# A change to a kernel

A Trainium2 kernel in Tile for eight cores. Each change is traced through the code before it is run; then its result is given, and at the end why.

## The inputs

From the reference program:

~~~python
D_MODEL = 1024
BATCH = 1
SEQ = 256
DEPTH = 1
CTX_LEN = 256
GRID_W = 64
N_MOD = 6
EPS = 1e-6
A_HEADS = 8
A_HEAD_DIM = 128
A_WIDTH = A_HEADS * A_HEAD_DIM
A_CHUNK = 64
B_GROUPS = 8
B_GROUP_DIM = 128
B_WIDTH = B_GROUPS * B_GROUP_DIM
B_CHUNK = 128
B_ROWS_PER_CHUNK = B_CHUNK // GRID_W
N_EXPERTS = 32
TOP_K = 4
D_EXPERT = 1024
SWIGLU_LIMIT = 7.0
SWIGLU_ALPHA = 1.702
MOE_BLOCK = 256
SPLITS = (A_WIDTH, A_WIDTH, A_WIDTH, A_WIDTH, A_WIDTH, B_WIDTH, B_WIDTH, D_MODEL, D_MODEL)
IN_WIDTH = 5 * A_WIDTH + 2 * B_WIDTH + 2 * D_MODEL
kernel_name = "hybrid_hgrn2_chunkmlp_moe_dit_block"
_drawn_inputs = setup_float32
def setup_float32(seed: int = 0) -> dict:
    key = jax.random.key(0)
    ks = jax.random.split(key, 24)
    nrm = lambda k, shape, s: s * jax.random.normal(k, shape, jnp.float32)
    L, E, F = DEPTH, N_EXPERTS, D_EXPERT
    return {
        'x': nrm(ks[0], (BATCH, SEQ, D_MODEL), 1.0),
        'c': nrm(ks[1], (BATCH, D_MODEL), 1.0),
        'ctx': nrm(ks[2], (BATCH, CTX_LEN, D_MODEL), 1.0),
        'c_ctx': nrm(ks[3], (D_MODEL,), 1.0),
        'norm1_g': 1.0 + nrm(ks[4], (L, D_MODEL), 0.02),
        'norm2_g': 1.0 + nrm(ks[5], (L, D_MODEL), 0.02),
        'w_mod': nrm(ks[6], (L, D_MODEL, N_MOD * D_MODEL), 0.5 * D_MODEL ** -0.5),
        'b_mod': nrm(ks[7], (L, N_MOD * D_MODEL), 0.02),
        'w_in': nrm(ks[8], (L, D_MODEL, IN_WIDTH), D_MODEL ** -0.5),
        'lb_fwd': nrm(ks[9], (L + 1, A_WIDTH), 0.1),
        'lb_bwd': nrm(ks[10], (L + 1, A_WIDTH), 0.1),
        'gnorm_g': 1.0 + nrm(ks[11], (L, A_HEAD_DIM), 0.02),
        'w_s': nrm(ks[12], (L, B_GROUPS, B_CHUNK, B_CHUNK), B_CHUNK ** -0.5),
        'b_s': nrm(ks[13], (L, B_GROUPS, B_CHUNK), 0.02),
        'w_branch_a': nrm(ks[14], (L, A_WIDTH, D_MODEL), A_WIDTH ** -0.5),
        'w_branch_b': nrm(ks[15], (L, B_WIDTH, D_MODEL), B_WIDTH ** -0.5),
        'w_out': nrm(ks[16], (L, D_MODEL, D_MODEL), D_MODEL ** -0.5),
        'w_router': nrm(ks[17], (L, D_MODEL, E), D_MODEL ** -0.5),
        'b_router': nrm(ks[18], (L, E), 0.01),
        'w1': nrm(ks[19], (L, E, D_MODEL, 2 * F), D_MODEL ** -0.5),
        'b1': nrm(ks[20], (L, E, 2 * F), 0.02),
        'w2': nrm(ks[21], (L, E, F, D_MODEL), F ** -0.5),
        'b2': nrm(ks[22], (L, E, D_MODEL), 0.02),
        'final_g': 1.0 + nrm(ks[23], (D_MODEL,), 0.02),
    }
def setup_float32(seed=0):
    import zlib
    import numpy as np
    out = dict(_drawn_inputs(seed))
    spreads = {}
    factors = {'ctx': 8.0,
     'c_ctx': 8.0,
     'norm1_g': 7.722,
     'norm2_g': 15.235,
     'lb_fwd': 8.0,
     'lb_bwd': 8.0,
     'gnorm_g': 8.0,
     'b_s': 8.0,
     'b_router': 38.012,
     'b1': 30.936,
     'b2': 64.0,
     'final_g': 8.121}
    for name, (base, spread) in spreads.items():
        noise = np.random.default_rng([zlib.crc32(name.encode()), seed]).standard_normal(out[name].shape)
        drawn = base * np.exp(spread * noise) if base else spread * noise
        out[name] = __import__('jax').numpy.asarray(drawn.astype(out[name].dtype))
    for name, factor in factors.items():
        out[name] = (out[name] * factor).astype(out[name].dtype)
    return out
def setup_inputs():
    return {k: jnp.asarray(v).astype(jnp.bfloat16) for k, v in setup_float32(0).items()}
~~~

## The kernel

This version passes the check below. Parts that the changes do not touch are left out, as marked.

~~~python
from concourse import mybir
import concourse.bass as bass
from concourse.kernels.custom_comms.mesh import (
    tile_mesh_einops_device,
)
BF = mybir.dt.bfloat16
F32 = mybir.dt.float32
I32 = mybir.dt.int32
U32 = mybir.dt.uint32
A = mybir.ActivationFunctionType
OP = mybir.AluOpType
AX = mybir.AxisListType
GROUPS = [list(range(8))]
C8 = ("core_a", "core_b", "hbm")
EPS = 1e-6
CAP = 64
DED = 12
NB = (7, 2, 3)
def input_shard_spec():
    return {
        "w_mod": (None, None, C8),
        "b_mod": (None, C8),
# ... lines 23 to 35 left out
def kernel(tc, ins, outs):
    nc = tc.nc
    V, S, T, G, SY = nc.vector, nc.scalar, nc.tensor, nc.gpsimd, nc.sync
    out = outs[0]
    SYNC = mybir.DependencyInfo(mybir.DependencyClass.Sync, mybir.DependencyReason.DATA)
    def gather(dst, src, pat, stream=None):
        tile_mesh_einops_device(tc, dst, src, repeat=pat, replica_groups=GROUPS, stream=stream)
    def rsq(dst, src, eps):
        G.tensor_scalar(dst, src, eps, None, OP.add)
        return G.tensor_tensor(dst, dst, negh[:, 0:dst.shape[1]], OP.pow)
    pid_v = nc.vector.partition_id()
    pid_sp = nc.sync.partition_id()
    with tc.sbuf_pool(name="const", bufs=1) as cp, tc.sbuf_pool(name="wt", bufs=DED) as wp, tc.sbuf_pool(name="early", bufs=1) as pe:
        xg = cp.tile([128, 8, 194], F32, name="xg")
        with tc.sbuf_pool(name="ph1", bufs=1) as p1, tc.psum_pool(name="ps1", bufs=7) as pp1:
            def bank(dt=F32, shape=(128, 512), name="bk"):
                return pp1.tile(list(shape), dt, name=name, tag="bk")
            xt = pe.tile([128, 4, 1024], BF, name="xt", tag="E2")
            SY.dma_start(out=xt[:, 0:2], in_=ins["x"][0].rearrange("(t p) d -> p t d", p=128))
            rows = p1.tile([16, 128], BF, name="rows")
# ... lines 56 to 58 left out
            wm = pe.tile([128, 8, 768], BF, name="wm", tag="E1")
# ... lines 60 to 62 left out
            bm = p1.tile([6, 128], BF, name="bm")
            rowb = p1.tile([21, 128], BF, name="rowb")
# ... lines 65 to 67 left out
            wr = p1.tile([128, 32], BF, name="wr")
            SY.dma_start(out=wr[:], in_=ins["w_router"][0])
            wi = pe.tile([128, 9, 8, 128], BF, name="wi", tag="E4")
            winv = ins["w_in"][0].rearrange("(k p) (s h c) -> p k s h c", p=128, s=9, h=8)
            ORDER = [6, 5, 2, 3, 0, 1, 4, 7, 8]
# ... lines 73 to 76 left out
            ws = p1.tile([128, 128], BF, name="ws")
            late += [SY.dma_start(out=ws[:], in_=ins["w_s"][0, 0])]
            bsr = p1.tile([1, 128], BF, name="bsr")
            late += [SY.dma_start(out=bsr[:], in_=ins["b_s"][0])]
            wbb = p1.tile([128, 8, 128], BF, name="wbb")
            late += [SY.dma_start(out=wbb[:], in_=ins["w_branch_b"][0].rearrange("(k p) c -> p k c", p=128))]
            wba = p1.tile([128, 8, 128], BF, name="wba")
            late += [SY.dma_start(out=wba[:], in_=ins["w_branch_a"][0].rearrange("(k p) c -> p k c", p=128))]
            xs = p1.tile([128, 2, 128], BF, name="xs")
            late += [SY.dma_start(out=xs[:], in_=ins["x"][0].rearrange("(t p) (h c) -> p t h c", p=128, h=8)[:, :, bass.ds(pid_sp, 1), :].rearrange("p t o c -> p t (o c)"))]
            wo = p1.tile([128, 8, 128], BF, name="wo")
            late += [SY.dma_start(out=wo[:], in_=ins["w_out"][0].rearrange("(k p) c -> p k c", p=128))]
            brt = cp.tile([128, 32], BF, name="brt")
            late += [SY.dma_start(out=brt[:], in_=ins["b_router"][:, :].broadcast_to([128, 32]))]
            b1t = cp.tile([4, 2048], BF, name="b1t")
            late += [SY.dma_start(out=b1t[:], in_=ins["b1"][0])]
            b2t = cp.tile([4, 1024], BF, name="b2t")
            late += [SY.dma_start(out=b2t[:], in_=ins["b2"][0])]
            fgr = cp.tile([128, 256], BF, name="fgr")
            late += [SY.dma_start(out=fgr[:], in_=ins["final_g"].rearrange("(q n) -> q n", q=4).unsqueeze(0).broadcast_to([32, 4, 256]))]
            pieces = {}
            def after(dma, *prods):
                for p in prods:
                    tc.add_manual_dep(dma.ins, p.ins.name, SYNC, reason="exchange first")
            def load(n, tile=None, prods=()):
                e, j = n // 12, n % 12
                if tile is None:
                    tile = wp.tile([128, 2048], BF, name="wt", tag="wt")[:]
                if j < 8:
                    i = SY.dma_start(out=tile, in_=ins["w1"][0, e].rearrange("(k p) f -> p k f", p=128)[:, j])
                else:
                    m = j - 8
                    i = SY.dma_start(out=tile.rearrange("p (a f) -> p a f", a=8), in_=ins["w2"][0, e].rearrange("(k p) f -> p k f", p=128)[:, :, 256 * m:256 * m + 256])
                after(i, *prods)
                pieces[e, j] = tile
            nxt = 0
            idb = cp.tile([128, 128], BF, name="idb")
            V.memset(idb[:], 1.0)
            G.affine_select(out=idb[:], in_=idb[:], pattern=[[-1, 128]], compare_op=OP.is_equal, fill=0.0, base=0, channel_multiplier=1)
            idf = p1.tile([128, 128], F32, name="idf")
            V.memset(idf[:], 1.0)
            G.affine_select(out=idf[:], in_=idf[:], pattern=[[-1, 128]], compare_op=OP.is_equal, fill=0.0, base=0, channel_multiplier=1)
            onesb = cp.tile([128, 128], BF, name="onesb")
            V.memset(onesb[:], 1.0)
            onesm = cp.tile([128, 128], BF, name="onesm")
            V.memset(onesm[:], 1.0 / 128)
            negh = cp.tile([128, 2], F32, name="negh")
            V.memset(negh[:], -0.5)
            epst = cp.tile([128, 1], F32, name="epst")
            V.memset(epst[:], EPS)
            onesf = cp.tile([128, 128], F32, name="onesf")
            V.memset(onesf[:], 1.0)
            sel6 = p1.tile([6, 6, 2, 2], BF, name="sel6")
# ... lines 130 to 132 left out
            mF = p1.tile([128, 64], I32, name="mF")
            mB = p1.tile([128, 64], I32, name="mB")
# ... lines 135 to 139 left out
            with tc.manual_schedule(engines={mybir.EngineType.Activation, mybir.EngineType.PE, mybir.EngineType.DVE}):
                S.preload_act_table_set("sigmoid_and_others")
                S.dma_start(out=bm[:], in_=ins["b_mod"][0].rearrange("(k p) -> k p", p=128))
                S.dma_start(out=rowb[0:8, :], in_=ins["norm1_g"][0].rearrange("(k p) -> k p", p=128))
                S.dma_start(out=rowb[8:16, :], in_=ins["norm2_g"][0].rearrange("(k p) -> k p", p=128))
                pr = bank(BF, (128, 16), "pr")
                T.transpose(pr[:], rows[:], idb[0:16, 0:16])
                ssq = p1.tile([128, 4], F32, name="ssq")
                rs1 = p1.tile([128, 4], F32, name="rs1")
                junk = p1.tile([128, 1024], BF, name="junk", tag="T4")
                junk2 = p1.tile([128, 1024], BF, name="junk2", tag="DE")
                xn = pe.tile([128, 4, 1024], F32, name="xn", tag="E3")
                nrm = []
                def norm(h):
                    S.activation(junk[:], xt[:, 2 * h], A.Square, scale=1.0 / 32, accum_out=ssq[:, 2 * h:2 * h + 1])
                    V.tensor_tensor_reduce(junk2[:], xt[:, 2 * h + 1], xt[:, 2 * h + 1], 1.0 / 1024, 0.0, OP.mult, OP.add, ssq[:, 2 * h + 1:2 * h + 2])
                    nrm.append(rsq(rs1[:, 2 * h:2 * h + 2], ssq[:, 2 * h:2 * h + 2], EPS))
                    for t in (2 * h, 2 * h + 1):
                        V.tensor_scalar(xn[:, t], xt[:, t], rs1[:, t:t + 1], None, OP.mult)
                ccol = p1.tile([128, 16], F32, name="ccol")
                csg = p1.tile([128, 16], F32, name="csg")
                sc = p1.tile([128, 2, 2, 8], BF, name="sc")
# ... lines 162 to 167 left out
                norm(1)
                def later(inst):
                    after(inst, nrm[1])
                triu = cp.tile([128, 128], BF, name="triu")
                V.memset(triu[:], 1.0)
                later(G.affine_select(out=triu[:], in_=triu[:], pattern=[[1, 128]], compare_op=OP.is_ge, fill=0.0, base=0, channel_multiplier=-1))
                sel4 = cp.tile([4, 4, CAP], BF, name="sel4")
                V.memset(sel4[:], 1.0)
                later(G.affine_select(out=sel4[:], in_=sel4[:], pattern=[[-1, 4], [0, CAP]], compare_op=OP.is_equal, fill=0.0, base=0, channel_multiplier=1))
                iot = cp.tile([128, CAP], F32, name="iot")
                later(G.iota(out=iot[:], pattern=[[1, CAP]], base=1, channel_multiplier=0, allow_small_or_imprecise_dtypes=True))
                ioe = cp.tile([128, 32], F32, name="ioe")
                later(G.iota(out=ioe[:], pattern=[[1, 32]], base=0, channel_multiplier=0, allow_small_or_imprecise_dtypes=True))
                bq = cp.tile([128, 128], F32, name="bq")
# ... lines 182 to 184 left out
                SC = p1.tile([128, 2, 256], BF, name="SC")
                V.memset(SC[:], 0.0)
                kh = p1.tile([128, 2, 256], BF, name="kh")
                V.memset(kh[:], 0.0)
                Xc = p1.tile([128, 2, 2, 257], F32, name="Xc")
                V.memset(Xc[:, :, :, 0:1], 0.0)
                iop = cp.tile([128, 16], F32, name="iop")
                later(G.iota(out=iop[:], pattern=[[-1, 16]], base=0, channel_multiplier=1, allow_small_or_imprecise_dtypes=True))
                mk8 = cp.tile([128, 8, 128], BF, name="mk8")
                V.memset(mk8[:], 0.0)
                pt = {}
                def turn(k, ts):
                    if k not in pt:
                        pt[k] = bank(F32, (128, 512), "pt")
                    for t in ts:
                        T.transpose(pt[k][:, 128 * t:128 * t + 128], xn[:, t, 128 * k:128 * k + 128], idf[:])
# ... lines 201 to 203 left out
                for k in range(8):
                    for j in range(6):
                        T.matmul(pm[:, j], wm[:, k, 128 * j:128 * j + 128], sc[:, :, :, k], start=(k == 0 and j == 0), stop=False, skip_group_check=True)
                T.matmul(pm[:], bm[:], sel6[:], start=False, stop=True, skip_group_check=True)
                msg1 = p1.tile([128, 12], F32, name="msg1")
                m1 = V.tensor_reduce(msg1[:].rearrange("p (j c) -> p j c", c=2), pm[:].rearrange("p j h c -> p j c h"), AX.X, OP.add)
                for i in wil[1:]:
                    after(i, m1)
                modg = cp.tile([128, 8, 12], F32, name="modg")
                gather(modg[:], msg1[:], "R p f -> S p R f", stream="m")
                for k in range(5):
                    turn(k, (2, 3))
                prb = bank(BF, (128, 21), "prb")
                T.transpose(prb[:], rowb[:], idb[0:21, 0:21])
                cols = cp.tile([128, 21], F32, name="cols")
                V.tensor_copy(cols[:], prb[:])
                dl = p1.tile([128, 2], F32, name="dl")
                V.tensor_tensor(dl[:], cols[:, 16:20:2], cols[:, 17:20:2], OP.subtract)
                lb = p1.tile([128, 2], F32, name="lb")
                olb = p1.tile([128, 2], F32, name="olb")
                nolb = p1.tile([128, 2], F32, name="nolb")
# ... lines 225 to 228 left out
                A1 = p1.tile([128, 2, 8], F32, name="A1")
                for c in range(2):
                    V.scalar_tensor_tensor(A1[:, c], mod[:, 8:16, c], 1.0, cols[:, 0:8], OP.add, OP.mult)
                A2 = cp.tile([128, 8], F32, name="A2")
                own = p1.tile([128, 3], F32, name="own")
                hT = pe.tile([128, 8, 512], BF, name="hT", tag="E2")
                def zA(s, n, ps=None):
                    ps = bank(F32, (128, n), "z")[:] if ps is None else ps
                    for k in range(8):
                        T.matmul(ps, wi[:, s, k], hT[:, k, 0:n], start=(k == 0), stop=(k == 7), skip_group_check=True)
                    return ps
                for k in range(8):
# ... lines 241 to 246 left out
                for k in range(8):
                    for t in range(2):
                        T.matmul(pv[:, t], hT[:, k, 128 * t:128 * t + 128], wi[:, 6, k], start=(k == 0 and t == 0), stop=(k == 7), skip_group_check=True)
                    T.matmul(pu_[:], wi[:, 5, k], hT[:, k, 0:256], start=(k == 0), stop=(k == 7), skip_group_check=True)
                er = p1.tile([128, 256], F32, name="er", tag="Ta")
                S.activation(er[:], pv[:].rearrange("p t c -> p (t c)"), A.Erf, scale=0.7071067811865476)
                eu = p1.tile([128, 256], F32, name="eu", tag="Tc")
                S.activation(eu[:], pu_[:], A.Erf, scale=0.7071067811865476)
                vg = p1.tile([128, 2, 128], F32, name="vg")
                V.scalar_tensor_tensor(vg[:].rearrange("p t c -> p (t c)"), er[:], 1.0, pv[:].rearrange("p t c -> p (t c)"), OP.add, OP.mult)
                msg2 = p1.tile([128, 12], F32, name="msg2")
# ... lines 258 to 264 left out
                stg = p1.tile([128, 8, 12], F32, name="stg")
                gather(stg[:], msg2[:], "R p f -> S p R f", stream="s")
                ug = p1.tile([128, 256], F32, name="ug")
                V.scalar_tensor_tensor(ug[:], eu[:], 1.0, pu_[:], OP.add, OP.mult)
# ... lines 269 to 272 left out
                wrs = p1.tile([128, 32], F32, name="wrs")
                V.tensor_scalar(wrs[:], wr[:], own[:, 1:2], None, OP.mult)
                wrf = p1.tile([128, 32], F32, name="wrf")
                V.tensor_copy(wrf[:], wr[:])
                s2b = p1.tile([128, 128], F32, name="s2b")
                V.tensor_scalar(s2b[:], onesf[:], own[:, 2:3], None, OP.mult)
                sg = p1.tile([128, 2, 512], F32, name="sg", tag="T4")
                kl = p1.tile([128, 2, 2, 512], F32, name="kl", tag="KL")
                kk, lf = kl[:, 0], kl[:, 1]
                for d in range(2):
                    S.activation(sg[:, d], zA(2 + d, 512), A.Sigmoid)
                S.preload_act_table_set("natural_log_exp_and_others")
                for d in range(2):
                    S.activation(lf[:, d], sg[:, d], A.Ln, scale=olb[:, d:d + 1], bias=lb[:, d:d + 1])
                    V.tensor_scalar(kk[:, d], sg[:, d], nolb[:, d:d + 1], olb[:, d:d + 1], OP.mult, OP.add)
                def sigm(name, ps):
                    u = p1.tile([128, 256], F32, name=name)
                    V.tensor_scalar(u[:], ps, -43.0, None, OP.max)
                    S.activation(u[:], u[:], A.Exp, scale=-1.0)
                    S.activation(u[:], u[:], A.Ln, bias=onesf[:, 0:1])
                    S.activation(u[:], u[:], A.Exp, scale=-1.0)
                    return u
                pzq = zA(0, 256)
                qq = sigm("qq", pzq)
                de = p1.tile([128, 4, 2, 256], F32, name="de", tag="DE")
# ... lines 298 to 302 left out
                g3 = p1.tile([128, 3, 2, 4], F32, name="g3")
                def scan(d, c):
                    V.tensor_tensor_scan(Xc[:, d, c, 1:257], onesf[:, 0:1].broadcast_to([128, 256]), lf[:, d, 256 * c:256 * c + 256], 0.0, OP.mult, OP.add)
                for d in range(2):
# ... lines 307 to 317 left out
                qs = p1.tile([128, 2, 256], BF, name="qs")
                ks = p1.tile([128, 2, 256], BF, name="ks")
                qb = p1.tile([128, 2, 256], BF, name="qb")
                ke = p1.tile([128, 2, 256], BF, name="ke")
                kd = p1.tile([128, 2, 256], BF, name="kd")
# ... lines 323 to 325 left out
                V.tensor_tensor(ke[:].rearrange(by, t=64), En.rearrange(by, t=64), gk, OP.mult)
                S.copy(ks[:], En)
                pvt = bank(F32, (128, 4, 128), "zt")
                for t in range(4):
                    for k in range(8):
                        T.matmul(pvt[:, t], hT[:, k, 128 * t:128 * t + 128], wi[:, 1, k], start=(k == 0 and t == 0), stop=(k == 7), skip_group_check=True)
                vt = p1.tile([128, 4, 128], BF, name="vt")
                S.copy(vt[:], pvt[:])
                pzo = zA(4, 256)
                pzg = pp1.tile([128, 2, 256], F32, name="pzg", tag="gate", bufs=1)
                for i in range(2):
                    for k in range(8):
                        T.matmul(pzg[:, i], wi[:, 7 + i, k], hT[:, k, 0:256], start=(i == 0 and k == 0), stop=(k == 7), skip_group_check=True)
                pw = bank(BF, (128, 128), "pw")
                T.transpose(pw[:], ws[:], idb[:])
                wsT = p1.tile([128, 128], BF, name="wsT")
                V.tensor_copy(wsT[:], pw[:])
                mv = p1.tile([128, 2, 2], F32, name="mv")
                rv = p1.tile([128, 2], F32, name="rv")
                vn = p1.tile([128, 2, 128], BF, name="vn")
# ... lines 346 to 352 left out
                kT = p1.tile([128, 8, 128], BF, name="kT")
                def turnk(h, src):
                    pk = bank(BF, (128, 4, 128), "pk")
                    for d in range(2):
                        for t in range(2):
                            T.transpose(pk[:, 2 * d + t], src[:, d, 128 * t:128 * t + 128], idb[:])
                    V.tensor_copy(kT[:, h:h + 4], pk[:])
                turnk(0, ke)
                V.tensor_tensor(Ep, Ep, qq[:].unsqueeze(1).broadcast_to([128, 2, 256]), OP.mult)
                S.copy(qs[:], Ep)
                G.tensor_tensor(qb[:].rearrange(by, t=64), Ep.rearrange(by, t=64), gq, OP.mult)
                V.tensor_tensor(kd[:], Ec, kk[:, :, 256:512], OP.mult)
                so = sigm("so", pzo)
                for d in range(2):
                    hv = slice(32 * d, 32 * d + 32)
                    V.tensor_copy(kh[:, d].rearrange("p (c t) -> p c t", t=64)[:, :, hv], En[:, d].rearrange("p (c t) -> p c t", t=64)[:, :, hv])
                for d in range(2):
# ... lines 370 to 376 left out
                    for b in range(2):
                        r = slice(64 * b, 64 * b + 64)
                        V.copy_predicated(scv[r, b:4:2], msk[r].unsqueeze(1).broadcast_to([64, 2, 64]), psc[r, b:4:2])
                pu = [bank(F32, (128, 4, 128), "pu%d" % b) for b in range(2)]
                for n in range(3):
                    for d in range(2):
                        c = n if d == 0 else 3 - n
                        r = slice(64 * (c % 2), 64 * (c % 2) + 64)
                        T.matmul(pu[c % 2][:, 2 * d + c // 2], kT[r, 2 * d + c // 2], vt[r, c // 2], start=True, stop=True)
                psb = bank(F32, (128, 288), "psb")
                T.matmul(psb[:, 256:288], s2b[:], wrf[:], start=True, stop=True, skip_group_check=True)
                for t in range(2):
                    V.tensor_scalar(vn[:, t], vg[:, t], mv[:, t, 0:1], rv[:, t:t + 1], OP.subtract, OP.mult)
                    tt = slice(128 * t, 128 * t + 128)
                    T.matmul(psb[:, tt], vn[:, t], wsT[:], start=False, stop=False, skip_group_check=True)
                    T.matmul(psb[:, tt], onesb[0:1, :], bsr[:], start=False, stop=True, skip_group_check=True)
                turnk(4, kd)
                ps0 = bank(F32, (128, 2, 128), "ps0")
                for d in range(2):
                    for t in range(2):
                        T.matmul(ps0[:, d], kT[:, 4 + 2 * d + t], vt[:, 2 + t], start=(t == 0 and d == 0), stop=(t == 1), skip_group_check=True)
                St = p1.tile([128, 4, 2, 128], F32, name="St", tag="T4")
                Sp = p1.tile([128, 4, 2, 128], BF, name="Sp")
                S.copy(St[:, 0], ps0[:])
                S.copy(Sp[:, 0], ps0[:])
                for n in range(1, 4):
                    for d in range(2):
                        c = n - 1 if d == 0 else 4 - n
                        V.scalar_tensor_tensor(St[:, n, d], St[:, n - 1, d], g3[:, 2, d, c:c + 1], pu[c % 2][:, 2 * d + c // 2], OP.mult, OP.add)
                    S.copy(Sp[:, n], St[:, n])
                V.scalar_tensor_tensor(so[:], so[:], cols[:, 20:21], pzo, OP.mult, OP.mult)
                msgb = p1.tile([128, 160], F32, name="msgb")
                V.scalar_tensor_tensor(msgb[:, 0:128].bitcast(BF), ug[:], 0.5, psb[:, 0:256], OP.mult, OP.mult)
                V.tensor_copy(msgb[:, 128:160], psb[:, 256:288])
                ygb = p1.tile([128, 8, 160], F32, name="ygb")
                gather(ygb[:], msgb[:], "R p f -> S p R f", stream="b")
                po = bank(F32, (128, 256), "po")
                for n in range(4):
                    for d in range(2):
                        c = n if d == 0 else 3 - n
                        cc = slice(64 * c, 64 * c + 64)
                        T.matmul(po[:, cc], Sp[:, n, d], qb[:, d, cc], start=(n == 0 and d == 0), stop=False, skip_group_check=True)
                for t in range(2):
                    tt = slice(128 * t, 128 * t + 128)
                    for d in range(2):
                        T.matmul(po[:, tt], vt[:, t], SC[:, d, tt], start=False, stop=(d == 1), skip_group_check=True)
                osq = p1.tile([128, 256], BF, name="osq")
                S.activation(osq[:], po[:], A.Square)
                pq = bank(F32, (128, 256), "pq")
                T.matmul(pq[:], onesm[:], osq[:], start=True, stop=True)
                ro = p1.tile([128, 256], F32, name="ro")
# ... lines 428 to 430 left out
                msg3 = p1.tile([128, 256], BF, name="msg3")
                m3 = V.tensor_tensor(msg3[:], so[:], ro[:], OP.mult)
                yga = p1.tile([128, 8, 256], BF, name="yga")
                gather(yga[:], msg3[:], "R p f -> S p R f", stream="a")
                for _ in range(NB[1]):
                    load(nxt, None, (m3,))
                    nxt += 1
                S.preload_act_table_set("sigmoid_and_others")
                gs = p1.tile([128, 2, 256], F32, name="gs")
                S.activation(gs[:], pzg[:], A.Sigmoid)
                S.preload_act_table_set("natural_log_exp_and_others")
                px = bank(BF, (128, 256), "px")
                for t in range(2):
                    T.transpose(px[:, 128 * t:128 * t + 128], xs[:, t], idb[:])
                xT = p1.tile([128, 256], F32, name="xT", tag="Ta")
                V.tensor_copy(xT[:], px[:])
# ... lines 447 to 455 left out
                msg4 = p1.tile([128, 256], BF, name="msg4")
                m4 = V.tensor_tensor(msg4[:], gs[:, 0], gs[:, 1], OP.add)
                mg = p1.tile([128, 8, 256], BF, name="mg")
                gather(mg[:], msg4[:], "R p f -> S p R f", stream="g")
                for _ in range(NB[2]):
                    load(nxt, None, (m4,))
                    nxt += 1
                pidf = cp.tile([128, 1], F32, name="pidf")
# ... lines 464 to 466 left out
                cb = cp.tile([128, 32], F32, name="cb")
# ... lines 468 to 472 left out
                xN = p1.tile([128, 2, 128], F32, name="xN", tag="Tb")
                xNb = p1.tile([128, 2, 128], BF, name="xNb")
                xq = p1.tile([128, 2, 128], BF, name="xq")
                msg5 = p1.tile([128, 194], F32, name="msg5")
# ... lines 477 to 479 left out
                for t in range(2):
# ... lines 481 to 483 left out
                    T.matmul(pst[:, 33 * t:33 * t + 32], xN[:, t], wrs[:], start=True, stop=True)
                    T.transpose(pxn[:, t], xNb[:, t], idb[:])
                    T.matmul(pst[:, 33 * t + 32:33 * t + 33], xq[:, t], onesb[:, 0:1], start=True, stop=True)
                m5a = V.tensor_copy(msg5[:, 0:128].bitcast(BF), pxn[:].rearrange("p t d -> p (t d)"))
                m5 = S.copy(msg5[:, 128:194], pst[:])
                gather(xg[:], msg5[:], "R p f -> S p R f", stream="x")
                g2r = cp.tile([128, 1024], F32, name="g2r")
                dg = p1.tile([128, 8, 128], BF, name="dg")
                dh = p1.tile([128, 8, 128], BF, name="dh")
                g2h = p1.tile([128, 8], BF, name="g2h")
# ... lines 494 to 496 left out
                for h in range(2):
                    pg = bank(F32, (128, 4, 128), "pg")
                    for k in range(4):
                        T.matmul(pg[:, k], dg[:, 4 * h + k], idb[:], start=True, stop=False)
                        T.matmul(pg[:, k], dh[:, 4 * h + k], idb[:], start=False, stop=True)
                    S.copy(g2r[:, 512 * h:512 * h + 512], pg[:].rearrange("p k n -> p (k n)"))
            while nxt < DED:
                load(nxt, None, (m5, m5a))
                nxt += 1
            for tag, cnt in (("E1", 3), ("E3", 4), ("E4", 4), ("E2", 2)):
                big = pe.tile([128, cnt, 2048], BF, name="w" + tag, tag=tag)
                for m in range(cnt):
                    load(nxt, big[:, m], (m5, m5a))
                    nxt += 1
        with tc.sbuf_pool(name="ph2", bufs=1) as p2, tc.psum_pool(name="ps2", bufs=1) as pp2:
            acc = [[pp2.tile([128, 512], F32, name="acc%d%d" % (t, h)) for h in range(2)] for t in range(2)]
            def bank2(dt=F32, shape=(128, 512), name="b2"):
                return pp2.tile(list(shape), dt, name=name, tag="b2", bufs=4)
            xgb = xg[:].rearrange("p r f -> p (r f)").bitcast(BF).rearrange("p (r f) -> p r f", r=8)
            st = p2.tile([128, 66], F32, name="st")
            V.tensor_reduce(st[:], xg[:, :, 128:194].rearrange("p r n -> p n r"), AX.X, OP.add)
            rs2 = p2.tile([128, 2], F32, name="rs2")
            S.activation(rs2[:], st[:, 32:66:33], A.Ln, bias=epst[:])
            S.activation(rs2[:], rs2[:], A.Exp, scale=-0.5)
            lg = p2.tile([128, 2, 32], F32, name="lg")
            m8 = p2.tile([128, 2, 8], F32, name="m8")
            ix = p2.tile([128, 2, 8], U32, name="ix")
# ... lines 524 to 527 left out
            xnb = p2.tile([128, 2, 8, 128], BF, name="xnb")
            for t in range(2):
                V.tensor_scalar(xnb[:, t], xgb[:, :, 128 * t:128 * t + 128], rs2[:, t:t + 1], None, OP.mult)
            ixf = p2.tile([128, 2, 4], F32, name="ixf")
            V.tensor_copy(ixf[:], ix[:, :, 0:4])
            nm = p2.tile([128, 2], F32, name="nm")
            V.tensor_scalar(nm[:], m8[:, :, 0], -1.0, None, OP.mult)
            ex = p2.tile([128, 2, 32], F32, name="ex")
            for t in range(2):
                S.activation(ex[:, t], lg[:, t], A.Exp, bias=nm[:, t:t + 1])
            hit = p2.tile([128, 8, 32], F32, name="hit")
            V.tensor_tensor(hit[:], ioe[:].unsqueeze(1).broadcast_to([128, 8, 32]), ixf[:].rearrange("p t j -> p (t j)").unsqueeze(2).broadcast_to([128, 8, 32]), OP.is_equal)
            mk = p2.tile([128, 2, 32], F32, name="mk")
            V.tensor_reduce(mk[:], hit[:].rearrange("p (t j) e -> p t e j", t=2), AX.X, OP.add)
            V.tensor_tensor(ex[:], ex[:], mk[:], OP.mult)
            sm = p2.tile([128, 2], F32, name="sm")
            V.tensor_reduce(sm[:], ex[:], AX.X, OP.add)
            V.reciprocal(sm[:], sm[:])
            mo = p2.tile([128, 2, 4], BF, name="mo")
            V.tensor_copy(mo[:], mk[:, :, bass.ds(pid_v * 4, 4)])
            wo_ = p2.tile([128, 2, 4], F32, name="wo_")
            V.tensor_tensor(wo_[:], ex[:, :, bass.ds(pid_v * 4, 4)], sm[:].unsqueeze(2).broadcast_to([128, 2, 4]), OP.mult)
            prk = bank2(F32, (128, 2, 4), "prk")
            T.matmul(prk[:, 0], triu[:], mo[:, 0], start=True, stop=True)
            T.matmul(prk[:, 1], onesb[:], mo[:, 0], start=False, stop=False, skip_group_check=True)
            T.matmul(prk[:, 1], triu[:], mo[:, 1], start=False, stop=True, skip_group_check=True)
            sl = p2.tile([128, 2, 4], F32, name="sl")
            V.tensor_tensor(sl[:], prk[:], mo[:], OP.mult)
            over = p2.tile([128, 2, 4], F32, name="over")
            V.scalar_tensor_tensor(over[:], sl[:], float(CAP), wo_[:], OP.is_gt, OP.mult)
            pcn = bank2(F32, (128, 4), "pcn")
            for t in range(2):
                T.matmul(pcn[:], onesb[:], mo[:, t], start=(t == 0), stop=(t == 1))
            cnt = p2.tile([128, 1], I32, name="cnt")
            V.tensor_reduce(cnt[:], pcn[:], AX.X, OP.max)
            OH = p2.tile([128, 8, CAP], BF, name="OH")
            V.tensor_tensor(OH[:], iot[:].unsqueeze(1).broadcast_to([128, 8, CAP]), sl[:].rearrange("p t e -> p (t e)").unsqueeze(2).broadcast_to([128, 8, CAP]), OP.is_equal)
            OW = p2.tile([128, 8, CAP], BF, name="OW")
            G.tensor_tensor(OW[:], OH[:], wo_[:].rearrange("p t e -> p (t e)").unsqueeze(2).broadcast_to([128, 8, CAP]), OP.mult)
            hg = p2.tile([128, 8, 4, CAP], BF, name="hg")
            for k in range(8):
                pgt = bank2(F32, (128, 4 * CAP), "pgt")
                for t in range(2):
                    T.matmul(pgt[:], xnb[:, t, k], OH[:, 4 * t:4 * t + 4].rearrange("p e s -> p (e s)"), start=(t == 0), stop=(t == 1))
                dst = hg[:, k].rearrange("p e s -> p (e s)")
                if k % 2:
                    V.tensor_scalar(dst, pgt[:], A2[:, k:k + 1], mod[:, 24 + k, 0:1], OP.mult, OP.add)
                else:
                    S.activation(dst, pgt[:], A.Identity, scale=A2[:, k:k + 1], bias=mod[:, 24 + k, 0:1])
            pwt = bank2(BF, (128, 2, 2, 128), "pwt")
            for t in range(2):
                for q in range(2):
                    T.transpose(pwt[:, q, t], OW[:, 4 * t + 2 * q:4 * t + 2 * q + 2].rearrange("p e s -> p (e s)"), idb[:])
            cw = p2.tile([128, 2, 2, 128], BF, name="cw")
            V.tensor_copy(cw[:], pwt[:])
            with tc.manual_schedule(engines={mybir.EngineType.Activation}):
                ysb = [p2.tile([128, 1024], BF, name="ysb%d" % q) for q in range(2)]
                def overflow():
                    big = [pe.tile([128, c, 2048], BF, name="o" + g, tag=g) for g, c in (("E1", 3), ("E3", 4), ("E4", 4), ("E2", 2))]
                    ow = [b[:, m] for b, c in zip(big, (3, 4, 4, 2)) for m in range(c)]
                    hd = p2.tile([128, 8, 256], BF, name="hd")
                    for k in range(8):
                        ph = bank2(BF, (128, 2, 128), "ph")
                        for t in range(2):
                            T.transpose(ph[:, t], xnb[:, t, k], idb[:])
                        V.tensor_scalar(hd[:, k], ph[:].rearrange("p t n -> p (t n)"), A2[:, k:k + 1], mod[:, 24 + k, 0:1], OP.mult, OP.add)
                    with tc.For_i(0, 4) as e:
                        es = p2.tile([4, 128], BF, name="es")
                        V.tensor_copy(es[:], sel4[:, bass.ds(e, 1), 0:1].rearrange("p a b -> p (a b)").broadcast_to([4, 128]))
                        ov_ = p2.tile([128, 2], F32, name="ov_")
                        V.tensor_copy(ov_[:].unsqueeze(2), over[:, :, bass.ds(e, 1)])
                        for j in range(12):
                            if j < 8:
                                SY.dma_start(out=ow[j], in_=ins["w1"][0, bass.ds(e, 1)].rearrange("o (k p) f -> p k (o f)", p=128)[:, j])
                            else:
                                SY.dma_start(out=ow[j].rearrange("p (a f) -> p a f", a=8), in_=ins["w2"][0, bass.ds(e, 1)].rearrange("o (k p) f -> p k (o f)", p=128)[:, :, 256 * j - 2048:256 * j - 1792])
                        for t in range(2):
                            tt = slice(128 * t, 128 * t + 128)
                            ad = p2.tile([128, 1024], BF, name="ad", bufs=1)
                            at = p2.tile([128, 8, 128], BF, name="at", bufs=1)
                            for f in range(2):
                                pzd = [bank2(F32, (128, 512), "pd%d" % i) for i in range(2)]
                                for i in range(2):
                                    ff = slice(1024 * i + 512 * f, 1024 * i + 512 * f + 512)
                                    T.matmul(pzd[i][:], es[:], b1t[:, ff], start=True, stop=False)
                                    for k in range(8):
                                        T.matmul(pzd[i][:], hd[:, k, tt], ow[k][:, ff], start=False, stop=(k == 7))
                                gd = p2.tile([128, 512], F32, name="gd", bufs=1)
                                sd = p2.tile([128, 512], F32, name="sd", bufs=1)
                                V.tensor_scalar(gd[:], pzd[0][:], 7.0, None, OP.min)
                                S.activation(sd[:], gd[:], A.Sigmoid, scale=1.702)
                                V.tensor_tensor(gd[:], gd[:], sd[:], OP.mult)
                                V.tensor_scalar(sd[:], pzd[1][:], 7.0, -7.0, OP.min, OP.max)
                                V.scalar_tensor_tensor(ad[:, 512 * f:512 * f + 512], sd[:], 1.0, gd[:], OP.add, OP.mult)
                            pat = bank2(BF, (128, 8, 128), "pat")
                            for j in range(8):
                                T.transpose(pat[:, j], ad[:, 128 * j:128 * j + 128], idb[:])
                            V.tensor_copy(at[:], pat[:])
                            for m in range(4):
                                mm = slice(256 * m, 256 * m + 256)
                                pyd = bank2(F32, (128, 256), "pyd")
                                T.matmul(pyd[:], es[:], b2t[:, mm], start=True, stop=False)
                                for j in range(8):
                                    T.matmul(pyd[:], at[:, j], ow[8 + m].rearrange("p (a f) -> p a f", a=8)[:, j], start=False, stop=(j == 7))
                                yd = p2.tile([128, 256], BF, name="yd", bufs=1)
                                V.scalar_tensor_tensor(yd[:], pyd[:], ov_[:, t:t + 1], g2r[:, mm], OP.mult, OP.mult)
                                T.matmul(acc[t][m // 2][:, 256 * (m % 2):256 * (m % 2) + 256], idb[:], yd[:], start=False, stop=True, skip_group_check=True)
                for e in range(4):
                    zg = bank2(F32, (128, 8, CAP), "zg")
                    zl = bank2(F32, (128, 8, CAP), "zl")
                    for k in range(-1, 8):
                        for f in range(16):
                            dst = (zg if f < 8 else zl)[:, f % 8]
                            if k < 0:
                                T.matmul(dst, b1t[:, 128 * f:128 * f + 128], sel4[:, e], start=(f % 8 == 0), stop=False, skip_group_check=True)
                            else:
                                T.matmul(dst, pieces[e, k][:, 128 * f:128 * f + 128], hg[:, k, e], start=False, stop=(k == 7), skip_group_check=True)
                    gt = p2.tile([128, 8, CAP], F32, name="gt", bufs=2)
                    sgm = p2.tile([128, 8, CAP], F32, name="sgm", bufs=2)
                    li = p2.tile([128, 8, CAP], F32, name="li", bufs=2)
                    ac = p2.tile([128, 8, CAP], BF, name="ac", bufs=2)
                    for f in range(2):
                        v = slice(4 * f, 4 * f + 4)
                        V.tensor_scalar(gt[:, v], zg[:, v], 7.0, None, OP.min)
                        S.activation(sgm[:, v], gt[:, v], A.Sigmoid, scale=1.702)
                        V.tensor_scalar(li[:, v], zl[:, v], 7.0, -7.0, OP.min, OP.max)
                        V.scalar_tensor_tensor(li[:, v], li[:, v], 1.0, gt[:, v], OP.add, OP.mult)
                        V.tensor_tensor(ac[:, v], li[:, v], sgm[:, v], OP.mult)
                    if e == 3:
                        most = nc.values_load(cnt[0:1, 0:1], min_val=0, max_val=256)
                        with tc.If(most > CAP):
                            overflow()
                        S.preload_act_table_set("natural_log_exp_and_others")
                    r = slice(64 * (e % 2), 64 * (e % 2) + 64)
                    py = [bank2(F32, (128, 512), "py%d" % h) for h in range(2)]
                    if e == 3:
                        msg6 = p2.tile([128, 8, 256], BF, name="msg6")
                    for m in range(4):
                        mm = slice(256 * m, 256 * m + 256)
                        half = slice(256 * (m % 2), 256 * (m % 2) + 256)
                        pym = py[m // 2][r, half]
                        T.matmul(pym, sel4[:, e], b2t[:, mm], start=True, stop=False, skip_group_check=True)
                        w = pieces[e, 8 + m].rearrange("p (a f) -> p a f", a=8)
                        for j in range(8):
                            T.matmul(pym, ac[:, j], w[:, j], start=False, stop=(j == 7), skip_group_check=True)
                        V.tensor_tensor(ysb[e // 2][r, mm], pym, g2r[r, mm], OP.mult)
                        if e % 2:
                            q = e // 2
                            for t in range(2):
                                T.matmul(acc[t][m // 2][:, half], cw[:, q, t], ysb[q][:, mm], start=(q == 0 and m % 2 == 0), stop=(q == 1), skip_group_check=True)
                                if q == 1:
                                    (V.tensor_copy, S.copy)[t](msg6[:, 4 * t + m], acc[t][m // 2][:, half])
                    for _ in range(12):
                        if nxt < 48:
                            load(nxt)
                            nxt += 1
                rx = p2.tile([128, 8, 256], BF, name="rx")
                tile_mesh_einops_device(tc, rx[:], msg6[:], rearrange="R (S p) m n -> S (p m) R n", replica_groups=GROUPS, stream="r")
                pz = bank2(F32, (128, 256), "pz")
                for t in range(2):
                    for q in range(4):
                        T.matmul(pz[:], mk8[:, 4 * t + q], xgb[:, 2 * q:2 * q + 2, 128 * t:128 * t + 128], start=(t == 0 and q == 0), stop=False)
                for r in range(8):
                    T.matmul(pz[:], idb[:], rx[:, r], start=False, stop=(r == 7))
                fsq = p2.tile([128, 256], F32, name="fsq")
                fss = p2.tile([128, 1], F32, name="fss")
                S.activation(fsq[:], pz[:], A.Square, scale=1.0 / 32, accum_out=fss[:])
                red = p2.tile([128, 256], F32, name="red")
                V.tensor_tensor(red[:], pz[:], fgr[:], OP.mult)
                pf = bank2(F32, (128, 1), "pf")
                T.matmul(pf[:], bq[:], fss[:], start=True, stop=True)
                rf = p2.tile([128, 1], F32, name="rf")
                S.activation(rf[:], pf[:], A.Ln, bias=epst[:])
                S.activation(rf[:], rf[:], A.Exp, scale=-0.5)
                ov = out[0].rearrange("(R tl) (q n) -> (tl q) R n", R=8, q=4)
                res = p2.tile([128, 256], BF, name="res")
                V.tensor_scalar(res[:, 0:128], red[:, 0:128], rf[:], None, OP.mult)
                S.activation(res[:, 128:256], red[:, 128:256], A.Copy, scale=rf[:])
                fin = p2.tile([128, 8, 256], BF, name="fin")
                for g in range(2):
                    gg = slice(64 * g, 64 * g + 64)
                    gather(fin[gg], res[gg], "R p f -> S p R f", stream="f%d" % g)
                    (SY, S)[g].dma_start(out=ov[gg], in_=fin[gg])
~~~

## The check

Each version is built for the chip and then run in the instruction-level simulator with its race detector on. The run must end, and the outputs must be finite and agree with the reference within bounds. A version can fail by a data race, a semaphore race, a deadlock, NaN or inf, wrong values, a read of memory that it has not written, or a refusal by the build. The simulator fills memory that was never written with NaN and refuses most reads of bytes that still belong to an earlier tile. Tile gives a tile its slot at its first write; tiles of one tag take their slots in the order in which the code first writes them, while other ready work may be reordered; a deadlock over slots is found when the kernel is built.

## Change 1, to the kernel above

~~~diff
--- before.py
+++ after.py
@@ -632,6 +632,22 @@
                                 yd = p2.tile([128, 256], BF, name="yd", bufs=1)
                                 V.scalar_tensor_tensor(yd[:], pyd[:], ov_[:, t:t + 1], g2r[:, mm], OP.mult, OP.mult)
                                 T.matmul(acc[t][m // 2][:, 256 * (m % 2):256 * (m % 2) + 256], idb[:], yd[:], start=False, stop=True, skip_group_check=True)
+                def y(e, m):
+                    r = slice(64 * (e % 2), 64 * (e % 2) + 64)
+                    mm = slice(256 * m, 256 * m + 256)
+                    pym = py[m // 2][r, 256 * (m % 2):256 * (m % 2) + 256]
+                    T.matmul(pym, sel4[:, e], b2t[:, mm], start=True, stop=False, skip_group_check=True)
+                    w = pieces[e, 8 + m].rearrange("p (a f) -> p a f", a=8)
+                    for j in range(8):
+                        T.matmul(pym, ac[:, j], w[:, j], start=False, stop=(j == 7), skip_group_check=True)
+                def ysc(e, m):
+                    r = slice(64 * (e % 2), 64 * (e % 2) + 64)
+                    mm = slice(256 * m, 256 * m + 256)
+                    V.tensor_tensor(ysb[e // 2][r, mm], py[m // 2][r, 256 * (m % 2):256 * (m % 2) + 256], g2r[r, mm], OP.mult)
+                def comb(e, m):
+                    q = e // 2
+                    for t in range(2):
+                        T.matmul(acc[t][m // 2][:, 256 * (m % 2):256 * (m % 2) + 256], cw[:, q, t], ysb[q][:, 256 * m:256 * m + 256], start=(q == 0 and m % 2 == 0), stop=(q == 1), skip_group_check=True)
                 for e in range(4):
                     zg = bank2(F32, (128, 8, CAP), "zg")
                     zl = bank2(F32, (128, 8, CAP), "zl")
@@ -654,39 +670,53 @@
                         V.scalar_tensor_tensor(li[:, v], li[:, v], 1.0, gt[:, v], OP.add, OP.mult)
                         V.tensor_tensor(ac[:, v], li[:, v], sgm[:, v], OP.mult)
                     if e == 3:
-                        most = nc.values_load(cnt[0:1, 0:1], min_val=0, max_val=256)
-                        with tc.If(most > CAP):
-                            overflow()
-                        S.preload_act_table_set("natural_log_exp_and_others")
-                    r = slice(64 * (e % 2), 64 * (e % 2) + 64)
+                        break
                     py = [bank2(F32, (128, 512), "py%d" % h) for h in range(2)]
-                    if e == 3:
-                        msg6 = p2.tile([128, 8, 256], BF, name="msg6")
                     for m in range(4):
-                        mm = slice(256 * m, 256 * m + 256)
-                        half = slice(256 * (m % 2), 256 * (m % 2) + 256)
-                        pym = py[m // 2][r, half]
-                        T.matmul(pym, sel4[:, e], b2t[:, mm], start=True, stop=False, skip_group_check=True)
-                        w = pieces[e, 8 + m].rearrange("p (a f) -> p a f", a=8)
-                        for j in range(8):
-                            T.matmul(pym, ac[:, j], w[:, j], start=False, stop=(j == 7), skip_group_check=True)
-                        V.tensor_tensor(ysb[e // 2][r, mm], pym, g2r[r, mm], OP.mult)
+                        y(e, m)
+                        ysc(e, m)
                         if e % 2:
-                            q = e // 2
-                            for t in range(2):
-                                T.matmul(acc[t][m // 2][:, half], cw[:, q, t], ysb[q][:, mm], start=(q == 0 and m % 2 == 0), stop=(q == 1), skip_group_check=True)
-                                if q == 1:
-                                    (V.tensor_copy, S.copy)[t](msg6[:, 4 * t + m], acc[t][m // 2][:, half])
+                            comb(e, m)
                     for _ in range(12):
                         if nxt < 48:
                             load(nxt)
                             nxt += 1
-                rx = p2.tile([128, 8, 256], BF, name="rx")
-                tile_mesh_einops_device(tc, rx[:], msg6[:], rearrange="R (S p) m n -> S (p m) R n", replica_groups=GROUPS, stream="r")
+            with tc.manual_schedule(engines={mybir.EngineType.Activation, mybir.EngineType.PE, mybir.EngineType.DVE}):
+                dum = bank2(F32, (128, 512), "dum")
+                for _ in range(7):
+                    T.matmul(dum[:], idb[:], xnb[:, 0, 0:4], start=True, stop=True, skip_group_check=True)
+                most = nc.values_load(cnt[0:1, 0:1], min_val=0, max_val=256)
+                with tc.If(most > CAP):
+                    overflow()
+                S.preload_act_table_set("natural_log_exp_and_others")
+                msg6 = p2.tile([128, 8, 256], BF, name="msg6")
+                py = [bank2(F32, (128, 512), "py%d" % h) for h in range(2)]
                 pz = bank2(F32, (128, 256), "pz")
+                def put(m):
+                    half = slice(256 * (m % 2), 256 * (m % 2) + 256)
+                    for t in range(2):
+                        (V.tensor_copy, S.copy)[t](msg6[:, 4 * t + m], acc[t][m // 2][:, half])
+                y(3, 0)
+                ysc(3, 0)
+                y(3, 1)
+                ysc(3, 1)
+                comb(3, 0)
+                put(0)
                 for t in range(2):
                     for q in range(4):
                         T.matmul(pz[:], mk8[:, 4 * t + q], xgb[:, 2 * q:2 * q + 2, 128 * t:128 * t + 128], start=(t == 0 and q == 0), stop=False)
+                y(3, 2)
+                ysc(3, 2)
+                comb(3, 1)
+                put(1)
+                y(3, 3)
+                ysc(3, 3)
+                comb(3, 2)
+                put(2)
+                comb(3, 3)
+                put(3)
+                rx = p2.tile([128, 8, 256], BF, name="rx")
+                tile_mesh_einops_device(tc, rx[:], msg6[:], rearrange="R (S p) m n -> S (p m) R n", replica_groups=GROUPS, stream="r")
                 for r in range(8):
                     T.matmul(pz[:], idb[:], rx[:, r], start=False, stop=(r == 7))
                 fsq = p2.tile([128, 256], F32, name="fsq")
~~~

### Trace

1. Hunks in order.
   - Hunk one adds three Python functions before the expert loop: `y(e, m)` (PE, writes `py`), `ysc(e, m)` (DVE, `py` to `ysb`) and `comb(e, m)` (PE, `ysb` to `acc`).
   - Hunk two, in the loop: `e == 3` now does `break` after `ac`, and trips 0 to 2 call the functions.
   - After the loop a second `manual_schedule` opens, for Activation, PE and DVE. It adds `dum` (tag `b2`, seven matmuls) and moves in `values_load`, the `If`, the preload, `msg6`, the last `py` pair and `pz`. Expert 3's tail is written out, with the `mk8` matmuls moved between `comb(3, 0)` and `y(3, 2)`.
   - The remaining tail (`rx`, `fsq` to `fin`) keeps its text and now lies in the second block.

2. Python names. `y` reads `py` and `ac` when called, so which tiles does it meet? In trip 0, `py` is rebound just before `y(0, 0)` and `ac` is this trip's. At `e = 3`, `ac` is bound and the `break` follows; nothing rebinds `ac` later. `py` is rebound after the `If`, before `y(3, 0)`. `overflow()` binds its own `e`, `t` and `big` locally and calls none of the three. Every name meets the intended tile.

3. Weight loads lost by the `break`. After phase one `nxt` is 12 + 3 + 4 + 4 + 2 = 25. Trip 0 loads 25 to 36, trip 1 loads 37 to 47 (11 pieces), and trip 2 finds `nxt = 48`. Trip 3 had nothing left to load. `pieces[3, 8..11]` are loads 44 to 47. With 12 `wt` slots, load 44 takes the slot of load 32, which is expert 2, j = 8, read last in `y(2, 0)`. That read precedes expert 3's tail and needs nothing from it, so the slot comes free.

4. Index equality with the removed text. For `e = 1`, `r` is 64 to 127, `pym` is `py[m // 2][r, 256*(m%2)...]`, and `ysc` and `comb` use the same `mm` and `half`. `comb(1, 0)` and `comb(1, 2)` have `start=True`; `comb(1, 1)` and `comb(1, 3)` have `start=False` on the other half of the bank, whose bits were cleared by the start just before. `comb(3, m)` has q = 1, so it accumulates. `ysb[1]` rows 0 to 63 come from `ysc(2, m)` and rows 64 to 127 from `ysc(3, m)`, so all rows that `comb(3, m)` reads are written.

5. Does the bit clearing by `y` harm a half that is already done? `y(3, 1)` starts with `start=True` in the bank of `py[0]`, rows 64 to 127. The Trainium skill (PSUM page) states that this clears the written bits over the bank and quadrants, not the data. The group of `y(3, 0)` has ended with j = 7, and nothing accumulates on it later, so its data stays readable.

6. PSUM slots. `acc` holds four banks and tag `b2` has four. First writes run `zg2, zl2, py0, py1` (e = 2), `zg3, zl3, dum`, then the tiles of the `If`, then `py0`, `pz`, `py1`, and last `pf`. Could `dum` block? `zg3` and `zl3` take the slots of expert 2's gates, released by the DVE gate ops; `dum` takes a slot from expert 2's `py`, released after `ysc(2, ..)`. Those need nothing later. `py[1]` is created before `pz` but first written after it; slots go by first write, so that order is harmless. At the end `py0`, `pz` and `py1` are three live banks while `zg3`, `zl3` and `dum` have no accessor left. `pf` finds a free one.

7. `dum` operands. `idb` is written in phase one in the `const` pool. `xnb[:, 0, 0:4]` is [128, 4, 128] BF, 512 moving columns, written by `V.tensor_scalar(xnb[:, t], ...)` for t = 0. The output is 512 fp32, exactly one bank of 2 KiB. Every matmul is `start=True` and nothing reads `dum`. Its seven writes are by one engine in issue order, which the Trainium skill states for matmul writes.

8. In-order queues: can PE, DVE and ACT wait in a circle?
   - PE: y0, y1, comb0, `mk8`, y2, comb1, y3, comb2, comb3, `rx` matmuls, `pf`.
   - DVE: ysc0, ysc1, put0, ysc2, put1, ysc3, put2, put3, `red`.
   - ACT: the t = 1 copies put0 to put3, then `fsq`.
   
   y1 waits for ysc0 (shared bank), which needs y0 only. comb0 waits for ysc0. put0 waits for comb0. ysc2 sits behind put0 and waits for y2, which sits behind comb0 and the `mk8` matmuls. comb1 waits for ysc1 and put0. y3 waits for ysc2; ysc3 sits behind put1, which needs comb1, earlier than y3. comb2 needs ysc2; comb3 needs ysc3 and put2, and put2 needs comb2, ahead of comb3 on PE. No edge points forward in all three lists, so there is no circle.

9. Bank conflict between `put(0)` reading half 0 of `acc[t][0]` and `comb(3, 1)` writing half 1. The Trainium skill warns that disjoint columns of one bank still collide. Both accesses are to the one tensor `acc[t][0]`, and Tile orders any same-bank pair of two engines within a tensor; code order puts `put(0)` first. `y(3, 2)`, between them on PE, writes `py[1]`, another bank. The V copy and the S copy of one `put` use different `acc` tiles. `put(2)` and `comb(3, 3)` repeat the pattern on `acc[t][1]`.

10. `pz` accumulation now stays open across `y(3, 2)` to `comb(3, 3)`. Those write `py[1]`, then `acc`, none of them in `pz`'s bank. Its bits thus survive until `T.matmul(pz[:], idb[:], rx[:, r], start=False, ...)`, which adds. `xgb` and `mk8` are ready since long before, so the earlier place reads written bytes.

11. The overflow branch. It adds into `acc` with `start=False` and previously ran after `comb(1, m)` and before the first q = 1 sum. It still does: trips 0 to 2 end before the `If`, and `comb(3, ..)` follows it. Its `pe` tiles replace pieces of experts 1 and 2 (loads 12 to 24), last read in gates and `y` of experts 1 and 2, all traced before. Inside, PE and DVE now keep code order: `ad` is complete before `pat`, `at` before `pyd`, `yd` before its `acc` matmul, so each consumer follows its producer.

12. `msg6`. Piece `4 * t + m` for t in 0, 1 and m in 0 to 3 covers all eight rows, by `put(0)` to `put(3)`, all before the exchange is issued. `rx` and its pattern are unchanged. Tables: the preload stands after the `If` as before, and the sigmoids of expert 3 come ahead of it on ACT. `S.copy` in `put` is filler in every set by the Trainium skill's account.

13. SBUF grows by nothing: `msg6` and `rx` are the same tiles, and `dum` is PSUM. Lines left out hold `mk8`, `mod` and `pz`-independent setup; none decides here.

14. Weighing. No fault was followed to an end. The riskiest new access is `comb(3, 1)` writing the bank that `put(0)` reads, ordered by `(V.tensor_copy, S.copy)[t](msg6[...], acc[t][m // 2][:, half])` standing before it on the same tensor; next comes slot order for `dum` and `pz`, which step 6 closes. The forecast is that the version passes.

Verdict before the run: it passes the check (chance of passing: 85 in 100).

### Result

The version passed the check.

## Why change 1 passed

A near version deadlocked:

~~~text
concourse.bass_interp.DeadlockException: Deadlock detected!
Tile ph_1817 (needed by I-1811, BassTileConditionalBlock from kernel.py::688) is waiting for a slot of tag 'b2' of pool 'ps2' (bufs=4); only 1 of that tag's slots is held (by py0_1785), but this control-flow block can't start until as many are free as its body uses.
If the tiles on a line above must be live at the same time, raise bufs= for their tag or give some of them another tag.
Core 0, ins I-2113, InstLoadActFuncSet from kernel.py::690 deadlocked waiting for instruction I-1811, BassTileConditionalBlock from kernel.py::688 to start in instruction I-2113
[cut]
~~~

From that version to this one:

~~~diff
--- before.py
+++ after.py
@@ -670,7 +670,7 @@
                         V.scalar_tensor_tensor(li[:, v], li[:, v], 1.0, gt[:, v], OP.add, OP.mult)
                         V.tensor_tensor(ac[:, v], li[:, v], sgm[:, v], OP.mult)
-                    py = [bank2(F32, (128, 512), "py%d" % h) for h in range(2)]
                     if e == 3:
                         break
+                    py = [bank2(F32, (128, 512), "py%d" % h) for h in range(2)]
                     for m in range(4):
                         y(e, m)
@@ -683,6 +683,7 @@
                             nxt += 1
             with tc.manual_schedule(engines={mybir.EngineType.Activation, mybir.EngineType.PE, mybir.EngineType.DVE}):
+                dum = bank2(F32, (128, 512), "dum")
                 for _ in range(7):
-                    T.matmul(py[0][:], idb[:], xnb[:, 0, 0:4], start=True, stop=True, skip_group_check=True)
+                    T.matmul(dum[:], idb[:], xnb[:, 0, 0:4], start=True, stop=True, skip_group_check=True)
                 most = nc.values_load(cnt[0:1, 0:1], min_val=0, max_val=256)
                 with tc.If(most > CAP):
@@ -690,4 +691,5 @@
                 S.preload_act_table_set("natural_log_exp_and_others")
                 msg6 = p2.tile([128, 8, 256], BF, name="msg6")
+                py = [bank2(F32, (128, 512), "py%d" % h) for h in range(2)]
                 pz = bank2(F32, (128, 256), "pz")
                 def put(m):
~~~

The tightest place is the start of `with tc.If(most > CAP):`. The rule comes from the message: this control-flow block cannot start until as many slots of tag `b2` are free as its body uses. Tag `b2` has four slots (`bufs=4`). With one held, three were free and the block still could not start, so its body needs all four.

In this version no `b2` tile is live across the block. `zg` and `zl` of expert 3 have their last readers in the gate ops before it. `dum` has only its seven matmuls. Expert 3's `py` pair is made after the block, and the first writes there run `py[0]` by `y(3, 0)`, then `pz`, then `py[1]` by `y(3, 2)`.

In the near version the `py` list stood before `if e == 3:`, and the seven matmuls wrote `py[0][:]` ahead of the block. `y(3, 0)`, behind the block, uses that same tile, so its slot could not be released. The block waited for the slot, and the slot's release waited for code after the block. The message names the holder, `py0_1785`, and the waiting tile, `ph_1817`. The separate `dum` and the later `py` line remove that cycle. The build found it, so no program from the near version existed to reach a chip.

The trace in hindsight. The forecast was right. Step 6 decided it: it lists first writes as "`dum`, then the tiles of the `If`, then `py0`, `pz`, `py1`", which is the order that leaves no slot held across the block. It did not count how many `b2` slots the block needs at its start, so it closed the slot question without the test that the near version fails; step 8 traced only the queues after the block. Recounted, `nxt` is 25 after phase one, loads 37 to 47 are 11, and load 44 takes load 32's slot. The pass settles, for the build and simulator, the doubts on slot order and the bank pair of step 9. The overflow branch of step 11 is not shown to have been taken.

To carry over. When a change writes a PSUM tile before a conditional block and uses that tile again after it, count the slots of its tag left free at the block's start against the slots the block's body needs; a scratch tile with no later use, and a first write after the block, hold none.
